# A change to a kernel

A Trainium2 kernel in Tile. Each change is traced through the code before it is run; then its result is given, and at the end why.

## The inputs

From the reference program:

~~~python
D_MODEL = 1024
BATCH = 1
SEQ = 128
DEPTH = 1
DEC_BATCH = 1
DEC_SEQ = 1024
PAST_LEN = 128
GRID_W = 64
S5_WIDTH = 512
S5_GROUP = 16
S5_GROUPS = S5_WIDTH // S5_GROUP
S5_STATE = 64
FFT_WIDTH = D_MODEL - S5_WIDTH
FFT_GROUPS = 4
FFT_GROUP = FFT_WIDTH // FFT_GROUPS
N_BRANCH = 2
IN_WIDTH = S5_WIDTH + FFT_WIDTH + N_BRANCH * D_MODEL
_FF_RAW = -(-8 * D_MODEL // 3)
D_FF = -(-_FF_RAW // 256) * 256
N_MOD = 6
EPS = 1e-6
kernel_name = "hybrid_s5_fnet_flow_step"
_drawn_inputs = setup_inputs
def setup_inputs(seed: int = 0) -> dict:
    key = jax.random.key(seed)
    ks = iter(jax.random.split(key, 40))
    f32 = jnp.float32
    D, G, P, H = D_MODEL, S5_GROUPS, S5_STATE, S5_GROUP
    def nrm(shape, scale):
        return jax.random.normal(next(ks), shape, f32) * scale
    lam_im_base = jnp.pi * jnp.arange(P, dtype=f32)
    return {
        "x_prompt": nrm((BATCH, SEQ, D), 1.0),
        "x_sample": nrm((DEC_BATCH, DEC_SEQ, D), 1.0),
        "state_s5": nrm((DEC_BATCH, DEPTH, 2, 2, G, P), 0.5),
        "c": nrm((DEC_BATCH, D), 1.0),
        "c_ctx": nrm((D,), 1.0),
        "norm1_g": 1.0 + nrm((DEPTH, D), 0.02),
        "norm2_g": 1.0 + nrm((DEPTH, D), 0.02),
        "w_ada": nrm((DEPTH, D, N_MOD * D), 0.5 * D ** -0.5),
        "b_ada": nrm((DEPTH, N_MOD * D), 0.01),
        "w_in": nrm((DEPTH, D, IN_WIDTH), D ** -0.5),
        "s5_lambda_re": -0.5 + nrm((DEPTH, 2, G, P), 0.01),
        "s5_lambda_im": lam_im_base + nrm((DEPTH, 2, G, P), 0.01),
        "s5_log_step": jax.random.uniform(next(ks), (DEPTH, 2, G), f32,
                                          math.log(1e-3), math.log(1e-1)),
        "s5_b_re": nrm((DEPTH, 2, G, P, H), (2 * H) ** -0.5),
        "s5_b_im": nrm((DEPTH, 2, G, P, H), (2 * H) ** -0.5),
        "s5_c_re": nrm((DEPTH, 2, G, H, P), P ** -0.5),
        "s5_c_im": nrm((DEPTH, 2, G, H, P), P ** -0.5),
        "s5_d": nrm((DEPTH, S5_WIDTH), 1.0),
        "w_glu": nrm((DEPTH, S5_WIDTH, S5_WIDTH), S5_WIDTH ** -0.5),
        "b_glu": nrm((DEPTH, S5_WIDTH), 0.01),
        "w_proj_s5": nrm((DEPTH, S5_WIDTH, D), S5_WIDTH ** -0.5),
        "w_proj_fft": nrm((DEPTH, FFT_WIDTH, D), FFT_WIDTH ** -0.5),
        "w_out": nrm((DEPTH, D, D), D ** -0.5),
        "w_ffn_gate": nrm((DEPTH, D, D_FF), D ** -0.5),
        "w_ffn_up": nrm((DEPTH, D, D_FF), D ** -0.5),
        "w_ffn_down": nrm((DEPTH, D_FF, D), D_FF ** -0.5),
        "final_norm_g": 1.0 + nrm((D,), 0.02),
    }
def setup_inputs(seed=0):
    import zlib
    import numpy as np
    out = dict(_drawn_inputs(seed))
    spreads = {}
    factors = {'norm1_g': 8.499,
     'norm2_g': 8.0,
     'b_ada': 3.057,
     's5_lambda_re': 20.035,
     's5_c_re': 3.328,
     's5_c_im': 3.293,
     'w_glu': 2.888,
     'b_glu': 64.0,
     'final_norm_g': 7.606}
    for name, (base, spread) in spreads.items():
        noise = np.random.default_rng([zlib.crc32(name.encode()), seed]).standard_normal(out[name].shape)
        drawn = base * np.exp(spread * noise) if base else spread * noise
        out[name] = __import__('jax').numpy.asarray(drawn.astype(out[name].dtype))
    for name, factor in factors.items():
        out[name] = (out[name] * factor).astype(out[name].dtype)
    return out
~~~

## The kernel

This version passes the check below. Parts that the changes do not touch are left out, as marked.

~~~python
import math
from contextlib import ExitStack
import numpy as np
import concourse.bass as bass
import concourse.tile as tile
from concourse import mybir
from concourse._compat import with_exitstack
F32 = mybir.dt.float32
F32R = mybir.dt.float32r
I32 = mybir.dt.int32
AF = mybir.ActivationFunctionType
ALU = mybir.AluOpType
PSUM = bass.MemoryType.PSUM
DRAM = bass.MemoryType.DRAM
D = 1024
NS = 1024
NP = 128
TOK = NS + NP
CH = 384
NCH = TOK // CH
NSV = "SSSVVVSSS"
KT = D // 128
FF = 2816
NF = FF // 128
G, P, H = 32, 64, 16
T = 8
CP, CS = NP // T, NS // T
CC = CP + CS
GQ = 4
GU = 8
NB = G // GQ
# ... lines 32 to 35 left out
NSG = 4
NW = 3
# ... lines 38 to 40 left out
NWH = 6
# ... lines 42 to 55 left out
def tile_flow_step(ctx: ExitStack, tc: tile.TileContext, a, o):
    nc = tc.nc
    V, S, PL, PE, SY = nc.vector, nc.scalar, nc.gpsimd, nc.tensor, nc.sync
    def open_pool(name, bufs=1, side="left", space=None):
        kw = {} if space is None else {"space": space}
        if space is DRAM:
            return tc.alloc_tile_pool(name=name, bufs=bufs, **kw)
        return tc.alloc_tile_pool(name=name, bufs=bufs, side=side, reuse_waits="tile", **kw)
    dram = open_pool("dram", space=DRAM)
    cst = open_pool("cst")
    wr = open_pool("wr")
# ... lines 67 to 71 left out
    def load(pool, name, src, shape, tag=None, dt=F32, eng=None, bufs=None):
        t = pool.tile(shape, dt, tag=tag or name, name=name, bufs=bufs)
        (eng or SY).dma_start(out=t, in_=src)
        return t
    def f32(ap):
        return ap.bitcast(F32)
    def half(src, name, eng=None, pool=None, bufs=4):
        w = (pool or wr).tile([128, 2, 512], F32R, tag="wh", bufs=bufs, name="wh_" + name)
        S.copy(out=w[:, 0], in_=src)
        (eng or PL).tensor_tensor(w[:, 1], src, f32(w[:, 0]), ALU.subtract)
        return w
    def weight(src, name, eng=None, pool=None):
        st = wr.tile([128, 1024], F32, tag="ws", bufs=2, name="ws_" + name)
        SY.dma_start(out=st, in_=src)
# ... lines 86 to 107 left out
    S.activation(out=cs[:, :, 0:2], in_=cT, func=AF.Silu)
# ... lines 109 to 112 left out
        S.activation(out=t, in_=v, func=AF.Sqrt)
        V.reciprocal(out=r, in_=t)
# ... lines 115 to 123 left out
                box["ps"] = aux_tile(f"ada{b}")
# ... lines 125 to 139 left out
    def ada_vec(pool, mod, kk, get, gain=None):
        def done(bb, mp):
# ... lines 142 to 151 left out
            else:
                V.scalar_tensor_tensor(res, pm3, 1.0,
                                       gain[:, 4 * bb:4 * bb + 4].unsqueeze(2).to_broadcast([128, 4, 2]),
                                       ALU.add, ALU.mult)
        return [st for bb in range(2)
                for st in ada_steps(pool, 2 * mod + bb, kk, get, lambda mp, bb=bb: done(bb, mp))]
    def ada_rows(pool, mod, kk, get, put):
        selb = load(pool, "selb", a["selb"], [128, 256])
        def done(b, mp):
            for g in range(2):
                ps = aux_tile(f"gps{mod}_{b}{g}")
                PE.matmul(ps, selb[:, 128 * g:128 * g + 128], mp, start=True, stop=True)
                put(g, 512 * b, ps)
        return [st for bb in range(2)
                for st in ada_steps(pool, 2 * mod + bb, kk, get, lambda mp, bb=bb: done(bb, mp))]
    def wa_ring(pool, kk, bufs):
        return lambda name: pool.tile([128, kk, 512], F32, tag="wa", bufs=bufs, name=name)
    ab0 = open_pool("ab0")
    pwa = open_pool("pwa")
    pSt = open_pool("pSt")
# ... lines 172 to 183 left out
    def norm_tr(t, ii=range(3)):
        if ii[0] == 0:
            xnT.append(pa.tile([128, KT, CH], F32, tag="xnT", bufs=3, name=f"xnT{t}"))
        for i in ii:
            tt = 3 * t + i
            for hh in range(2):
                ps = mm_tile(f"tr{tt}_{hh}")
# ... lines 191 to 195 left out
                if hh:
                    S.copy(out=dst, in_=src)
                else:
                    V.tensor_copy(dst, src)
    hs = [ab0.tile([128, 2, KT, CH], F32R, tag=f"h{t}", name=f"h{t}") for t in range(2)]
    def h_split(t, k, eng):
        src, hi, lo = xnT[t][:, k, :], hs[t][:, 0, k, 0:CH], hs[t][:, 1, k, 0:CH]
        S.copy(out=hi, in_=src)
        last[t] = eng.tensor_tensor(lo, src, f32(hi), ALU.subtract).ins
# ... lines 205 to 208 left out
    def h_chunk(t, ks=range(KT)):
        if t == 2 and ks[0] == 0:
            hs.append(abc.tile([128, 2, KT, CH + 2], F32R, tag="h2", name="h2"))
            S.copy(out=hs[2][:, 0, :, CH:CH + 2], in_=mods[0])
            V.tensor_tensor(hs[2][:, 1, :, CH:CH + 2], mods[0], f32(hs[2][:, 0, :, CH:CH + 2]), ALU.subtract)
        runs = [(0, CH, 0)] if t < 2 else [(0, 256, 0), (256, CH, 1)]
        for k in ks:
            for (c0, c1, g) in runs:
                V.tensor_scalar(xnT[t][:, k, c0:c1], xnT[t][:, k, c0:c1], mods[1][:, k, g:g + 1], None, ALU.mult)
# ... lines 218 to 220 left out
    g1T = cst.tile([128, KT], F32, tag="g1T", name="g1T")
# ... lines 222 to 227 left out
    def mmh(ps, w, t, k, first, last):
        w, wsl = w[k // 4], slice(128 * (k % 4), 128 * (k % 4) + 128)
        ps, hi, lo = ps[:, 0:CH + 2 * (t == 2)], hs[t][:, 0, k, :], hs[t][:, 1, k, :]
# ... lines 231 to 233 left out
    def proj_half(w, t, name, hf, ps=None):
        ps = ps or mm_tile(name)
        for k in range(4 * hf, 4 * hf + 4):
            mmh(ps, w, t, k, k == 0, k == KT - 1)
        return ps
    pwu = open_pool("pwu", side="right")
    pw = open_pool("pw", side="right")
    uss = {}
    for q in (1, 0, 3, 2):
        uss[q] = pw.tile([128, T, CC], F32, tag=f"us{q}", name=f"us{q}")
    def evac_u(q, t, ps):
        us = uss[q]
        if t < 2:
            S.copy(out=us[:, ::-1, CP + 48 * t:CP + 48 * t + 48], in_=ps[:, 0:CH].rearrange("p (c s) -> p s c", s=T))
# ... lines 248 to 250 left out
        S.activation(out=us[:, ::-1, CP + 96:CC], in_=ps[:, 0:256].rearrange("p (c s) -> p s c", s=T),
                     func=AF.Identity, bias=ub[:, 0:1])
        S.activation(out=us[:, ::-1, 0:CP], in_=ps[:, 256:CH].rearrange("p (c s) -> p s c", s=T),
                     func=AF.Identity, bias=ub[:, 1:2])
        V.tensor_scalar(us[:, :, CP:CP + 96], us[:, :, CP:CP + 96], ub[:, 0:1], None, ALU.add)
# ... lines 256 to 258 left out
        SY.dma_start(out=sel2, in_=a["sel2"])
        SY.dma_start(out=g1T, in_=a["g1T"])
# ... lines 261 to 264 left out
    def load_s5():
        for n_, z in (("log_step", "lst"), ("lam_re", "lre"), ("lam_im", "lim")):
            sp[z] = load(pSt, z, a[n_], [128, G])
    def proj_unit(w, t, name):
        ps = mm_tile(name)
        for k in range(KT):
            mmh(ps, w, t, k, k == 0, k == KT - 1)
        return ps
    def u_unit(q, t):
        evac_u(q, t, proj_unit(wu[q], t, f"u{q}_{t}"))
# ... lines 275 to 307 left out
    def st(name, shape, bufs=None):
        return pS.tile(shape, F32, tag=name, name=name, bufs=bufs)
    def tt_(name, shape=(128, G), bufs=None):
# ... lines 311 to 315 left out
    def vexp(x, out, nm):
        n_, r_, p_, e_ = tt_(nm + "n"), tt_(nm + "r"), tt_(nm + "p"), tt_(nm + "e")
        i_ = pSt.tile([128, G], I32, tag=nm + "i", name=nm + "i")
        PL.tensor_scalar(n_, x, 1.4426950408889634, 12582912.0, ALU.mult, ALU.add)
        PL.tensor_scalar(n_, n_, 12582912.0, None, ALU.subtract)
# ... lines 321 to 336 left out
    PL.tensor_scalar(n_, n_, 12582912.0, None, ALU.subtract)
# ... lines 338 to 361 left out
    Ak = tt_("Ak", (128, 2, 9, G))
    Fk = tt_("Fk", (128, 2, T, G))
    t1 = tt_("t1", (128, 2, 8, G))
    t2 = tt_("t2", (128, 2, 8, G))
    fin, h0 = st("fin", [128, 2, G]), st("h0", [128, 2, G])
    s1_, s2_ = fin.unsqueeze(2), h0.unsqueeze(2)
# ... lines 368 to 371 left out
    def cmul(out, x, br, bi, n, t1=t1, t2=t2):
        sh = [128, 2, n, G]
        PL.tensor_tensor(t1[:, :, 0:n], x, br.unsqueeze(1).unsqueeze(1).to_broadcast(sh), ALU.mult)
        PL.tensor_tensor(t2[:, :, 0:n], x, bi.unsqueeze(1).unsqueeze(1).to_broadcast(sh), ALU.mult)
        PL.tensor_tensor(out[:, 0], t1[:, 0, 0:n], t2[:, 1, 0:n], ALU.subtract)
# ... lines 377 to 379 left out
    fr2 = st("f", [128, 2, G])
# ... lines 381 to 383 left out
    V.reciprocal(out=den, in_=q1)
# ... lines 385 to 387 left out
    PL.tensor_scalar(nr, Ak[:, 0, 1, :], 1.0, None, ALU.subtract)
# ... lines 389 to 392 left out
    PL.tensor_tensor(fr2[:, 0], q1, den, ALU.mult)
    PL.tensor_tensor(q1, ni, lre, ALU.mult)
    PL.tensor_tensor(q2, nr, lim, ALU.mult)
    PL.tensor_tensor(q1, q1, q2, ALU.subtract)
    PL.tensor_tensor(fr2[:, 1], q1, den, ALU.mult)
    fA = st("fA", [128, 2, NB, T, GQ])
    cmul(Fk, Ak[:, :, 0:8], fr2[:, 0], fr2[:, 1], T)
    Aw = st("Aw", [128, 2, T, G])
    NL = 7
    Sg = st("Sg", [128, 3, NL, G])
# ... lines 403 to 407 left out
    g2T = load(cst, "g2T", a["g2T"], [128, KT])
    SY.dma_start(out=h0, in_=a["h0"])
    dq = load(pS, "dq", a["dq"], [128, 8])
    eyeq = load(pS, "eyeq", a["eyeq"], [128, H])
    def in_unit(j0, nm, piece, out, func):
        for f in range(2):
            w = weight(a["w_in"][j0 + f], f"{nm}{f}", eng=V)
            sh = psh.tile([128, 2], F32, tag="sh", bufs=2, name=f"sh{f}_{nm}")
            for t in (2, 0, 1):
                ps, dst = proj_unit(w, t, f"{nm}{f}_{t}"), piece(f, t)
                if t == 2:
                    S.copy(out=sh, in_=ps[:, CH:CH + 2])
# ... lines 420 to 424 left out
    Ud, Kd, Yd = [], [], []
# ... lines 426 to 432 left out
    with tc.issue_after(last[1]):
        V.tensor_copy(Aw[0:64], Ak[0:64, :, 1:9])
        V.tensor_copy(Aw[64:128], Ak[64:128, :, 8:0:-1])
        for ri in range(2):
            for rows, ts in ((slice(0, 64), slice(None)), (slice(64, 128), slice(None, None, -1))):
                V.tensor_copy(fA[rows, ri], Fk[rows, ri, ts].rearrange("p t (q g) -> p q t g", g=GQ))
    pSt.release()
    pwa.release()
    abc = open_pool("abc")
    psh = open_pool("psh")
    ft = psh.tile([128, 6, 128], F32, tag="ft", name="ft")
    fad = dram.tile([NB * T, 3, GQ, 128], F32, tag="fad", name="fad")
# ... lines 445 to 447 left out
    S.copy(out=ft[:, 0:2], in_=ps_[:, 0:256])
    S.activation(out=ft[:, 2:4], in_=ps_[:, 256:512], func=AF.Copy, scale=-1.0)
    S.copy(out=ft[:, 4:6], in_=ps_[:, 256:512])
    for b in range(2):
        for z in range(3):
            SY.dma_start(out=fad[32 * b:32 * b + 32, z], in_=ft[:, 2 * z + b])
    h_chunk(2)
    u_unit(3, 1)
    u_unit(2, 2)
    u_unit(3, 2)
    u_unit(0, 2)
    u_unit(1, 2)
    for q in range(4):
        ud = dram.tile([T, H, GU * CC], F32, tag=f"ud{q}", name=f"ud{q}")
        SY.dma_start(out=ud.rearrange("s h (g c) -> (h g) s c", g=GU), in_=uss[q])
        Ud.append(ud)
        Yd.append(dram.tile([T, H, GU * CC], F32, tag=f"yd{q}", name=f"yd{q}"))
    for q in range(NB):
        Kd.append(dram.tile([H, GQ, 240], F32, tag=f"kd{q}", name=f"kd{q}"))
# ... lines 467 to 480 stand in the diff
                                          ap=[[n3, T], [0, H], [1, n3]]))
        Bt = q5.tile([128, 2, GQ * 128], F32, tag="Bt", bufs=2, name=f"Bt{q}")
# ... lines 483 to 495 stand in the diff
        def bp(par, ri):
            return par[:, ri].unsqueeze(2).to_broadcast(sh)
        def v4(t, ri):
# ... lines 499 to 534 stand in the diff
                                        ps[:, 112:128], ALU.mult, ALU.add).ins
        kd = Kd[q]
        for g4 in range(4):
            SY.dma_start(out=kd[:, g4::4, :], in_=KX[32 * g4:32 * g4 + 16])
        Tm = q5.tile([128, GQ, 128], F32, tag="T", bufs=2, name=f"T{q}")
        win = bass.AP(tensor=kd.tensor, offset=kd.offset,
                      ap=[[16, T], [GQ * 240, H], [240, GQ], [1, 128]])
        SY.dma_start(out=Tm, in_=win)
        with tc.issue_after(i_):
            V.tensor_tensor(Gt, FA_[:, 0:1].to_broadcast([128, 2, GQ * 128]), Bt, ALU.mult)
# ... lines 545 to 555 stand in the diff
            for g0 in range(0, GQ, 2):
                ng = 2
                ps = aux_tile(f"v{q}_{ri}{g0}")
                for g in range(ng):
                    PE.matmul(ps[:, CC * g:CC * g + CC], Win[:, ri, 128 * (g0 + g):128 * (g0 + g) + 128],
                              U[:, g0 + g, :], start=True, stop=True)
                v = ps[:, 0:CC * ng].rearrange("p (g c) -> p g c", g=ng)
                xg = X[:, ri, g0:g0 + ng]
                S.copy(out=xg[0:64, :, 1:CC + 1], in_=v[0:64])
                S.copy(out=xg[64:128, :, CP + 1:CC + 1], in_=v[64:128, :, CC - 1:CP - 1:-1])
                S.copy(out=xg[64:128, :, 1:CP + 1], in_=v[64:128, :, CP - 1::-1])
        def step(lv, dst, src):
            m = dst.shape[3]
            shp = [128, 2, GQ, m]
            A, B = (q5.tile([128, 2, GQ, CC // 2], F32, tag=f"{z}{q % 2}", name=f"{z}{q}_{lv}_{m}")[:, :, :, 0:m] for z in ("ta", "tb"))
            V.tensor_tensor(A, src, Sc[:, 0, lv, gs].unsqueeze(1).unsqueeze(3).to_broadcast(shp), ALU.mult)
            V.tensor_tensor(B, src, Sg[:, :, lv, gs].unsqueeze(3).to_broadcast(shp), ALU.mult)
            V.tensor_tensor(dst, dst, A, ALU.add)
            V.tensor_tensor(dst, dst, B[:, ::-1], ALU.add)
        for lv in range(4):
            d = 1 << lv
            step(lv, X[:, :, :, 2 * d:CC + 1:2 * d], X[:, :, :, d:CC + 1 - d:2 * d])
        V.tensor_copy(fin[:, :, gs], X[:, :, :, CP])
        V.tensor_copy(X[:, :, :, CP], h0[:, :, gs])
        for lv in range(4, 7):
            d = 16 << (lv - 4)
            step(lv, X[:, :, :, CP + d:CC:16], X[:, :, :, CP:CC - d:16])
        for lv in (3, 2, 1, 0):
            d = 1 << lv
            step(lv, X[:, :, :, 3 * d:CC + 1:2 * d], X[:, :, :, 2 * d:CC + 1 - d:2 * d])
        return U, X
    def s5_out(q, W, Tm, U, X):
        Xo = q5.tile([128, 2, GQ, CC], F32, tag="Xo", name=f"Xo{q}")
        S.copy(out=Xo[0:64], in_=X[0:64, :, :, 0:CC])
        S.copy(out=Xo[64:128, :, :, 0:CP], in_=X[64:128, :, :, CP - 1::-1])
        S.copy(out=Xo[64:128, :, :, CP:CC], in_=X[64:128, :, :, CC - 1:CP - 1:-1])
        ys = q5.tile([128, GQ, CC], F32, tag="gty", name=f"ys{q}")
        for g0 in range(0, GQ, 2):
            ng = 2
            ps = aux_tile(f"y{q}_{g0}")
            for g in range(ng):
                gg = g0 + g
                pg = ps[:, CC * g:CC * g + CC]
                PE.matmul(pg, Tm[:, gg, :], U[:, gg, :], start=True, stop=False)
                PE.matmul(pg, W[:, 0, 128 * gg:128 * gg + 128], Xo[:, 0, gg, :], start=False, stop=False)
                PE.matmul(pg, W[:, 1, 128 * gg:128 * gg + 128], Xo[:, 1, gg, :], start=False, stop=True)
            S.copy(out=ys[:, g0:g0 + ng, :], in_=ps[:, 0:CC * ng].rearrange("p (g c) -> p g c", g=ng))
        u0 = GQ * q % GU
        SY.dma_start(out=Yd[GQ * q // GU].rearrange("s h (g c) -> (s h) g c", g=GU)[:, u0:u0 + GQ, :], in_=ys)
    SG = []
    UF = []
    def gate(p):
        fu, j0 = (AF.Sigmoid, 8 + 2 * p) if p < 8 else (AF.Identity, 2 * p - 12)
        dst = [dram.tile([128, TOK], F32, tag=f"ind{j0 + f}", name=f"ind{j0 + f}") for f in range(2)]
        (SG if p < 8 else UF).extend(dst)
        def piece(f, t):
            return q5.tile([128, CH], F32, tag="sg", bufs=NSG, name=f"in{j0 + f}_{t}")
        in_unit(j0, f"g{p}", piece, lambda f, t, t_: S.dma_start(out=dst[f][:, CH * t:CH * t + CH], in_=t_), fu)
# ... lines 614 to 624 stand in the diff
            gate(ORD[q])
        if q == NB - 1:
            for p in ORD[NB:]:
                gate(p)
        s5_out(q, pre[q][0], pre[q][2], *run_[q])
        if q < NB - 2:
# ... lines 631 to 636 stand in the diff
        return pf.tile([128, TOK], F32, tag="uf", bufs=NUF, name=f"uf{g}")
    Fq = load(pf, "Fq", a["fF"], [128, 128])
    uft = [uf_tile(g) for g in range(2)]
    for g in range(2):
        SY.dma_start(out=uft[g], in_=UF[g])
    Ct = [load(pf, f"Ct{i}", a["fC"][i], [128, 258]) for i in range(4)]
    St = [load(pf, f"St{i}", a["fS"][i], [128, 257]) for i in range(4)]
    c512 = load(pf, "c512", a["f512"], [1, 258])
    C1 = load(pf, "C1", a["fC1"], [128, 128])
    S1 = load(pf, "S1", a["fS1"], [128, 128])
    VPc = pf.tile([128, 5, 256], F32, tag="VPc", name="VPc")
    VPs = pf.tile([128, 5, 256], F32, tag="VPs", name="VPs")
    VPn = pf.tile([128, 5, 4], F32, tag="VPn", name="VPn")
    V5c = pf.tile([1, 260], F32, tag="V5c", name="V5c")
    V.memset(VPs, 0.0)
    u512 = pf.tile([128, 4], F32, tag="u512", name="u512")
    def fft_rows(g):
        uf = uft[g]
        ue = pf.tile([128, 512], F32, tag="ue", bufs=2, name=f"ue{g}")
        uo = pf.tile([128, 512], F32, tag="uo", bufs=2, name=f"uo{g}")
        V.tensor_tensor(ue[:, 1:512], uf[:, 1:512], uf[:, 1023:512:-1], ALU.add)
        V.tensor_tensor(uo[:, 1:512], uf[:, 1:512], uf[:, 1023:512:-1], ALU.subtract)
# ... lines 659 to 662 left out
        for lt in range(4):
            rows = slice(256 * (lt % 2) + lt // 2, 256 * (lt % 2) + 256, 2)
            PE.matmul(pv[:, 65 * lt:65 * lt + 65], ue[:, rows], Fq[:, 0:65], start=True, stop=True)
            PE.matmul(pv[:, 260 + 63 * lt:323 + 63 * lt], uo[:, rows], Fq[:, 65:128], start=True, stop=True)
# ... lines 667 to 670 left out
        S.copy(out=VPc[:, 0:4, 64 * g:64 * g + 64], in_=pe4[:, :, 0:64])
        V.tensor_copy(VPn[:, 0:4, g:g + 1], pe4[:, :, 64:65])
        V.tensor_copy(VPs[:, 0:4, 64 * g + 1:64 * g + 64], po4)
        S.copy(out=VPc[:, 4, 64 * g:64 * g + 64], in_=pp[:, 0:64])
        V.tensor_copy(VPn[:, 4, g:g + 1], pp[:, 64:65])
        V.tensor_copy(VPs[:, 4, 64 * g + 1:64 * g + 64], pp[:, 65:128])
        S.copy(out=V5c[:, 64 * g:64 * g + 64], in_=pp[0:1, 128:192])
# ... lines 678 to 684 left out
    psh.release()
    abc.release()
    ab0.release()
    pz = open_pool("pz")
# ... lines 689 to 703 left out
    S.copy(out=nod, in_=nb[0:4, 0:256])
    S.copy(out=ny[:, 256:257], in_=na[0:4, 256:257])
    V.tensor_tensor(ny[:, 0:256], na[0:4, 0:256], nod, ALU.add)
    V.tensor_tensor(ny[:, 512:256:-1], na[0:4, 0:256], nod, ALU.subtract)
    S.copy(out=ny[:, 516:644], in_=nb[0:4, 256:384])
    for p in range(2):
        cs_ = slice(128 * p, 128 * p + 128)
        ev, od, oo, pp = mm_tile(f"ev{p}"), mm_tile(f"od{p}"), mm_tile(f"oo{p}"), aux_tile(f"fp{p}")
        for h in range(2):
            PE.matmul(od[:, 0:256], VPc[:, 2 + h, cs_], Ct[2 + h][:, 0:256], start=(h == 0), stop=(h == 1))
        for h in range(2):
            PE.matmul(oo[:, 0:255], VPs[:, h, cs_], St[h][:, 1:256], start=(h == 0), stop=(h == 1))
        for h in range(2):
            PE.matmul(oo[:, 255:511], VPs[:, 2 + h, cs_], St[2 + h][:, 1:257], start=(h == 0), stop=(h == 1))
        for h in range(2):
            PE.matmul(ev[:, 0:257], VPc[:, h, cs_], Ct[h][:, 0:257], start=(h == 0), stop=False)
        PE.matmul(ev[:, 0:257], V5c[:, cs_], c512[:, 0:257], start=False, stop=True)
        PE.matmul(pp[:, 0:128], VPc[:, 4, cs_], C1, start=True, stop=True)
        PE.matmul(pp[:, 128:256], VPs[:, 4, cs_], S1, start=True, stop=True)
        osb = pf.tile([128, 640], F32, tag="osb", bufs=1, name=f"osb{p}")
        S.copy(out=osb[:, 0:256], in_=od[:, 0:256])
        S.copy(out=osb[:, 256:511], in_=oo[:, 0:255])
        S.copy(out=osb[:, 512:640], in_=pp[:, 128:256])
        V.tensor_tensor(slo[:, 1:256], oo[:, 255:510], osb[:, 256:511], ALU.add)
        V.tensor_tensor(shi[:, 1:256], oo[:, 255:510], osb[:, 256:511], ALU.subtract)
        V.tensor_copy(slo[:, 256:257], oo[:, 510:511])
        V.tensor_tensor(alo[:, 0:256], ev[:, 0:256], osb[:, 0:256], ALU.add)
        V.tensor_tensor(ahi, ev[:, 0:256], osb[:, 0:256], ALU.subtract)
        V.tensor_copy(alo[:, 256:257], ev[:, 256:257])
        dp = pf.tile([128, 2, 644], F32, tag="dp", bufs=2, name=f"dp{p}")
        for v, op in ((0, ALU.subtract), (1, ALU.add)):
# ... lines 735 to 737 left out
        def emit_yf(kt, v):
# ... lines 739 to 741 left out
            for dst, src in segs:
                S.copy(out=dst[:, 0], in_=src)
                PL.tensor_tensor(dst[:, 1], src, f32(dst[:, 0]), ALU.subtract)
# ... lines 745 to 751 left out
        def tile(self, shape, dt, tag, bufs, name):
            t_ = pf.tile([128, 512], F32, tag={"adab": "uo", "modp": "ue"}[tag], bufs=2, name=name)
            return t_[0:1] if tag == "adab" else t_
# ... lines 755 to 760 left out
    pg = open_pool("pg", side="right")
# ... lines 762 to 764 left out
    for q in range(4):
        zt = pg.tile([128, T, CC], F32, tag="zt", bufs=2, name=f"zt{q}")
        SY.dma_start(out=zt, in_=Yd[q].rearrange("s h (g c) -> (h g) s c", g=GU))
        S.activation(out=z32[:, q, 0:NS].rearrange("p (c s) -> p s c", s=T), in_=zt[:, :, CP:CC],
                     func=AF.Gelu_apprx_tanh)
        S.activation(out=z32[:, q, NS:TOK].rearrange("p (c s) -> p s c", s=T), in_=zt[:, :, 0:CP],
                     func=AF.Gelu_apprx_tanh)
        for t in range(NCH):
            zs = z32[:, q, CH * t:CH * t + CH]
            S.copy(out=zc[t][:, 0, q], in_=zs)
            V.tensor_tensor(zc[t][:, 1, q], zs, f32(zc[t][:, 0, q]), ALU.subtract)
    wgl = [weight(a["w_glu"][jj], f"glu{jj}") for jj in range(2)]
    for t in range(NCH):
        z2.append(pz.tile([128, 2, 4, CH], F32R, tag="z", bufs=4, name=f"z2_{t}"))
        for j in range(4):
            ps = mm_tile(f"glu{j}_{t}")
            for k in range(4):
                c0 = 512 * (j % 2) + 128 * k
                mm3(ps[:, 0:CH], wgl[j // 2], c0, zc[t], (slice(None), k, slice(None)),
                    k == 0, k == 3)
            sgz = pg.tile([128, CH], F32, tag="sgz", bufs=2, name=f"sgz{j}_{t}")
            S.activation(out=sgz, in_=ps[:, 0:CH], func=AF.Sigmoid, bias=bglu[:, j:j + 1])
            V.tensor_tensor(sgz, sgz, z32[:, j, CH * t:CH * t + CH], ALU.mult)
            S.copy(out=z2[t][:, 0, j], in_=sgz)
            V.tensor_tensor(z2[t][:, 1, j], sgz, f32(z2[t][:, 0, j]), ALU.subtract)
    pg.release()
    pf.release()
    pgb = open_pool("pgb", side="right")
    gb2_ = pgb.tile([128, 2, D], F32, tag="gb", name="gb2")
    gb2 = [gb2_[:, 0], gb2_[:, 1]]
    pm0 = open_pool("pm0", side="right")
    pM = open_pool("pM", side="right")
    mc = [[pm0.tile([128, KT, CH], F32R, tag=f"m0{v}", name=f"m0{v}") for v in "ab"]]
    for t in range(1, NCH):
        m_ = pM.tile([128, 2, KT, CH], F32R, tag=f"m{t}", name=f"m{t}")
        mc.append([m_[:, 0], m_[:, 1]])
    get_wa = wa_ring(pM, 2, 2)
    pm_ = open_pool("pm", side="right")
# ... lines 803 to 808 left out
    g5d = dram.tile([2, D], F32, tag="g5d", name="g5d")
    def put2(g, c0, ps):
        S.copy(out=gb2[g][:, c0:c0 + 512], in_=ps)
    bg += ada_rows(pm_, 2, 2, get_wa, put2)
    def proj_pair(j):
        nonlocal nsl
        w = weight(a["w_pj"][j], f"pj{j}")
        for t in range(NCH):
            cs_ = slice(CH * t, CH * t + CH)
            sl = []
            for v in range(2):
                sl.append(sgc[:, nsl % 8, :])
                nsl += 1
                SY.dma_start(out=sl[v], in_=SG[8 * v + j][:, cs_])
            p1_, p2_ = mm_tile(f"p1_{j}_{t}"), mm_tile(f"p2_{j}_{t}")
            for k in range(4):
                mm3(p1_[:, 0:CH], w, 128 * k, z2[t], (slice(None), k, slice(None)),
                    k == 0, k == 3)
            for k in range(4):
                mm3(p2_[:, 0:CH], w, 512 + 128 * k, yf, (slice(None), k, cs_),
# ... lines 829 to 833 left out
            if j == KT - 1 and t == NCH - 1:
                V.tensor_copy(hi, sl[0])
            else:
                S.copy(out=hi, in_=sl[0])
            V.tensor_tensor(lo, sl[0], f32(hi), ALU.subtract)
            for _ in range(1 + (nsl % 12 != 0) * XBG):
                if bg:
                    bg.pop(0)()
    for j in range(KT):
        proj_pair(j)
    run(bg)
    pm_.release()
    pz.release()
    wr.release()
    wr = open_pool("wrB")
    pTA = open_pool("pTA")
    TA = pTA.tile([128, 5 * TW], F32R, tag="TA", name="TA")
    psp.release()
    psp = pst_ = open_pool("psB", space=PSUM)
    TAv = TA.rearrange("p (t v b k c) -> p t v b k c", t=5, v=2, b=7, k=4)
    x1d = dram.tile([9, 128, D], F32, tag="x1d", name="x1d")
    pss, xns = {}, {}
    pss_ = open_pool("pss")
    HK = (0, 0, 1, 1, 2, 1, 1, 0)
    def weight_ws(src, name, n=1024):
        st = wr.tile([128, n], F32, tag="ws", bufs=NWS, name="ws_" + name)
        SY.dma_start(out=st, in_=src)
        return st
    def split(src, name, eng=None, pool=None):
        w = (pool or wr).tile([128, 2, src.shape[-1]], F32R, tag="wh", bufs=6 if pool else NWH, name="wh_" + name)
# ... lines 864 to 876 stand in the diff
                    p = pss[t][i][n]
                    PE.matmul(p, mc[t][0][:, k, ts_], w[n][:, 0], start=(k == 0), stop=False)
                    PE.matmul(p, mc[t][0][:, k, ts_], w[n][:, 1], start=False, stop=False)
                    PE.matmul(p, mc[t][1][:, k, ts_], w[n][:, 0], start=False, stop=(k == KT - 1))
            for _ in range(HK[k]):
                if hooks:
                    hooks.pop(0)()
    scr = {}
    def scratch(pool, t):
        if t == 0:
            scr[0] = [pool.tile([128, KT * CH], F32, tag=f"m0{v}", name=f"scr0{v}") for v in "ab"]
        else:
            s_ = pool.tile([128, 2 * KT * CH], F32, tag=f"m{t}", name=f"scr{t}")
            scr[t] = [s_[:, 0:KT * CH], s_[:, KT * CH:]]
    def slot(t, i, n=1):
        return scr[t][i // 3][:, 1024 * (i % 3):1024 * (i % 3 + n)]
    HBS = (0, 0, 0, 0, 1, 0, 2, 0, 3)
    XS = (2, 0, 2, 2, 1, 0, 2, 0, 2)
    def out_norm(t):
        A, X = {}, {}
# ... lines 897 to 899 left out
        def load_x(i):
            tt = 3 * t + i
            X[i] = slot(XS[tt], 3) if XS[tt] < 2 else wr.tile([128, D], F32, tag="fsA", name=f"xr{tt}")
            SY.dma_start(out=X[i], in_=a["x"][128 * tt:128 * tt + 128, :])
        def evac(i):
            tt = 3 * t + i
            for n in range(2):
                ns = slice(512 * n, 512 * n + 512)
# ... lines 908 to 911 left out
        for i in range(3):
            tt = 3 * t + i
            x, xn = X[i], A[i]
            for n in range(2):
                ns = slice(512 * n, 512 * n + 512)
# ... lines 917 to 925 left out
    def h2_hooks(t):
        hbs = {}
        def half(i, hh):
# ... lines 929 to 952 left out
            if hh == 1:
                V.tensor_tensor(hb[:, 4], hb[:, 0], hb[:, 1], ALU.subtract)
                V.tensor_tensor(hb[:, 6], hb[:, 2], hb[:, 0], ALU.subtract)
                V.tensor_tensor(hb[:, 5], hb[:, 2], hb[:, 4], ALU.subtract)
                V.tensor_tensor(hb[:, 7], hb[:, 5], hb[:, 3], ALU.subtract)
                if tt == 5:
                    late.append(lambda: store(hb, tt))
                else:
                    store(hb, tt)
        def store(hb, tt):
            tv = TAv[:, tt] if tt < 5 else subs["B"][0][:, tt - 5]
            S.copy(out=tv[:, 0], in_=hb[:, 1:8])
            for eng, b0, b1 in ((V, 0, 4), (PL, 4, 7)) if tt < 6 else ((V, 0, 5), (PL, 5, 7)):
                eng.tensor_tensor(tv[:, 1, b0:b1], hb[:, b0 + 1:b1 + 1], f32(tv[:, 0, b0:b1]), ALU.subtract)
# ... lines 967 to 975 left out
    pM.release()
    pT = open_pool("pT", side="right")
# ... lines 978 to 982 left out
    psp.release()
    B11, B22, B21, T1, T2, T3, T4 = range(7)
    ffd = dram.tile([NF, 128, TOK], F32, tag="ffd", name="ffd")
# ... lines 986 to 988 left out
    def open_sub(s, pools, tpool, tag=None):
# ... lines 990 to 993 left out
        if tag:
            t_ = tpool.tile([128, KT * CH], F32, tag=tag, name="fst" + s)
# ... lines 996 to 1002 left out
    LO, HI = slice(0, 512), slice(512, 1024)
# ... lines 1004 to 1010 left out
    def ffn_unit(p, kind, which, hooks=()):
        hooks = list(hooks)
        gate_ = kind == "g"
        src = a["w_g"] if gate_ else a["w_u"]
# ... lines 1015 to 1025 left out
        s1 = wr.tile([128, 512], F32, tag="S1", name="s1_" + nm)
# ... lines 1027 to 1031 left out
        def product(w, tb, z):
            for s in which:
                tv, nt, _ = subs[s]
# ... lines 1035 to 1037 left out
                for k in range(4):
                    ks = slice(128 * k, 128 * k + 128)
# ... lines 1040 to 1043 left out
            if hooks:
                with ExitStack() as es:
                    for i_ in ev.values() if p else ():
                        es.enter_context(tc.issue_after(i_))
                    hooks.pop(0)()
        def ve(*x):
            ev["V"] = V.tensor_tensor(*x).ins
        def sc(**x):
            ev["S"] = S.copy(**x).ins
# ... lines 1053 to 1066 left out
        h = split(a11, nm + "a11", le(0))
        PL.tensor_tensor(s1, a21, a22, ALU.add)
        PL.tensor_tensor(a21, a21, a11, ALU.subtract)
        PL.tensor_tensor(a11, s1, a11, ALU.subtract)
        product(h, B11, "Z")
        each(lambda s, b, t, fs: sc(out=t[:, 0], in_=b["Z"]))
        h = split(a11, nm + "s2", le(1))
        product(h, T2, "W")
        each(lambda s, b, t, fs: ve(t[:, 0], t[:, 0], b["W"], ALU.add))
        h = split(a21, nm + "s3", le(2))
        product(h, T3, "X")
        each(lambda s, b, t, fs: ve(t[:, 1], t[:, 0], b["X"], ALU.subtract))
        h = split(s1, nm + "s1", le(3))
# ... lines 1080 to 1082 left out
        h = split(a12, nm + "a12", le(4))
        PL.tensor_tensor(a12, a12, a11, ALU.subtract)
        product(h, B21, "Z")
        put(0, 1, "Z")
        h = split(a22, nm + "a22", le(5))
        product(h, T4, "X")
        each(lambda s, b, t, fs: ve(t[:, 2], t[:, 0], b["X"], ALU.subtract))
        put(1, 1, 2)
        h = split(a12, nm + "s4", le(6))
# ... lines 1092 to 1094 left out
        if not gate_:
            for s in which:
                _, nt, c0 = subs[s]
                st_ = dict(out=ffd[2 * p:2 * p + 2, :, c0:c0 + 128 * nt].rearrange("f p c -> p f c"),
                           in_=fsl[s].rearrange("p f t e c -> p f (t e c)"))
                if p == NF // 2 - 1:
                    last_st.append(st_)
# ... lines 1102 to 1105 left out
    ps1 = open_pool("psF1", space=PSUM)
    pst_ = open_pool("psT", space=PSUM, side="right")
    open_sub("A", {z: ps1 for z in "ZWXY"}, wr)
    def ada5():
        pa_ = [pst_.tile([128, 512], F32, tag="ad", bufs=2, name=f"ad{b}") for b in range(2)]
        box = {}
        def slot_(name):
            return wr.tile([128, 2, 512], F32, tag="wh", bufs=NWH, name=name)
# ... lines 1114 to 1126 left out
        def rows():
            mp, rw = slot_("mp5"), slot_("row5")
            for b in range(2):
                S.copy(out=mp[:, b], in_=pa_[b])
                ps = pst_.tile([128, 512], F32, tag="ad", bufs=2, name=f"ad5r{b}")
                PE.matmul(ps[0:2], sel2, mp[:, b], start=True, stop=True)
                S.copy(out=rw[0:2, b], in_=ps[0:2])
            SY.dma_start(out=g5d.rearrange("g (b c) -> g b c", b=2), in_=rw[0:2])
        return [bias] + [lambda b=b, hh=hh: step(b, hh) for b in range(2) for hh in range(4)] + [rows]
    hk, no = h2_hooks(2), (lambda: None)
    a5 = ada5()
    def take(n, h=None):
        st_ = [a5.pop(0) for _ in range(n)]
# ... lines 1140 to 1147 left out
    pst_.release()
    ps2 = open_pool("psF2", space=PSUM)
    open_sub("B", {z: ps2 for z in "ZWXY"}, pm0, "m0a")
    ad = {m: dram.tile([7, 128, 2, 512], F32, tag=f"ad{m}", name=f"ad{m}") for m in range(STD[0])}
    stg = pm0.tile([128, 3, 2, 512], F32R, tag="m0b", name="stg")
    nstg = 0
    def a_steps(m):
        a_ = {f"{f}{z}": ra[m][:, f, h] for f in range(2) for z, h in (("L", LO), ("H", HI))}
        def comb(out, x, y, op=ALU.subtract):
            V.tensor_tensor(a_[out], a_[x], a_[y], op)
        def p6():
            comb("0H", "0H", "1H", ALU.add)
            comb("0L", "0H", "0L")
        def one(ki):
            nonlocal nstg
            src = a_[dict(P1="0L", P2="1L", P6="0L", P7="0L", P4="1H", P5="0H", P3="1L")[KEYS[ki]]]
            st_ = stg[:, nstg % 3]
            nstg += 1
            S.copy(out=st_[:, 0], in_=src)
            V.tensor_tensor(st_[:, 1], src, f32(st_[:, 0]), ALU.subtract)
# ... lines 1168 to 1171 left out
        p7a, p7b = (lambda: comb("1L", "1L", "0L")), (lambda: comb("0L", "1H", "0L"))
# ... lines 1173 to 1184 left out
    ps2.release()
    ps1.release()
    pss_.release()
    pTA.release()
# ... lines 1189 to 1196 left out
    AT, BT, PT, raws, araw, wraw = {}, {}, {}, {}, {}, {}
    pR = pE = pW = None
    def ringed(kind, shape, dt, tag, n, tag2, n2, name):
# ... lines 1200 to 1203 left out
        return wr.tile(shape, dt, tag=tag, bufs=n, name=name)
# ... lines 1205 to 1210 left out
    def split2(w, src, eng=None):
        S.copy(out=w[:, 0], in_=src)
# ... lines 1213 to 1255 left out
        SY.dma_start(out=pr, in_=ffd[2 * m:2 * m + 2][:, :, NS:TOK].rearrange("f p c -> p f c"))
# ... lines 1257 to 1270 left out
            B = wr.tile([128, 2, 512], F32R, tag="wh" if ki < 6 else "ftA", bufs=NWH if ki < 6 else 1, name=f"B0{key}")
# ... lines 1272 to 1274 left out
        BT[m, key] = split2(B, bsrc, V)
# ... lines 1276 to 1281 left out
        BT[m, (k, n)] = split2(b_new(f"B{m}{k}{n}"), bsrc, V)
    def bank(z, name):
        return psp.tile([128, 2, 512], F32, tag=z, name=name)
    def prods(ps, terms, first, last=True):
# ... lines 1286 to 1290 left out
    def prod(ps, ms, key, r, first):
        for p in range(2):
            c0 = 256 * r + 128 * p
            prods(ps[:, p], [(AT[m, key][:, :, c0:c0 + 128], BT[m, key]) for m in ms], first)
    def prodp(ps, ms, key, f, first, stop=True):
# ... lines 1296 to 1299 left out
    def add_to(dst, ps, first=False):
# ... lines 1301 to 1304 left out
    def block(bi, step):
# ... lines 1306 to 1309 left out
        U = [bank("Z", f"U0{bi}"), bank("W", f"U1{bi}")]
# ... lines 1311 to 1350 left out
        Z = bank("Z", f"Zp{bi}")
# ... lines 1352 to 1385 left out
        S.activation(out=sq, in_=ACC[:, tt, HI if h else LO], func=AF.Square, accum_out=ss9[:, tt, h:h + 1])
# ... lines 1387 to 1402 left out
    def quad1(ps, i, j, r, p):
        c0 = 256 * r + 128 * p
# ... lines 1405 to 1534 left out
def _layout(i):
# ... lines 1536 to 1558 left out
    rows = []
# ... lines 1560 to 1574 left out
    for n in "bc":
        ri = []
# ... lines 1577 to 1600 left out
~~~

## The check

Each version is built for the chip and then run in the instruction-level simulator with its race detector on. The run must end, and the outputs must be finite and agree with the reference within bounds. A version can fail by a data race, a semaphore race, a deadlock, NaN or inf, wrong values, a read of memory that it has not written, or a refusal by the build. The simulator fills memory that was never written with NaN and refuses most reads of bytes that still belong to an earlier tile. Tile gives a tile its slot at its first write; tiles of one tag take their slots in the order in which the code first writes them, while other ready work may be reordered; a deadlock over slots is found when the kernel is built.

## Change 1, to the kernel above

~~~diff
--- before.py
+++ after.py
@@ -467,14 +467,24 @@
     pw.release()
     pwu.release()
     pa.release()
+    pbb = open_pool("pbb", side="right")
+    BP = pbb.tile([128, 2, G, H], F32, tag="BP", name="BP")
+    SY.dma_start(out=BP, in_=a["b_p"])
+    CP_ = pbb.tile([128, 2, G, H], F32, tag="CP", name="CP")
+    SY.dma_start(out=CP_, in_=a["c_p"])
+    BB = pbb.tile([128, 2, G * H + H], F32, tag="BB", name="BB")
+    BT = pbb.tile([128, 2, G, H], F32, tag="BT", name="BT")
+    b4 = BB[:, :, 0:G * H].rearrange("p r (g h) -> p r g h", g=G)
+    PL.memset(BB[:, :, G * H:], 0.0)
+    PL.tensor_scalar(CP_[:, 1], CP_[:, 1], -1.0, None, ALU.mult)
+    for ri in range(2):
+        fb = [fr2[:, r].unsqueeze(2).to_broadcast([128, G, H]) for r in range(2)]
+        PL.tensor_tensor(b4[:, ri], BP[:, ri], fb[0], ALU.mult)
+        PL.tensor_tensor(BT[:, ri], BP[:, 1 - ri], fb[1], ALU.mult)
+        PL.tensor_tensor(b4[:, ri], b4[:, ri], BT[:, ri], ALU.subtract if ri == 0 else ALU.add)
     q5 = open_pool("q5", side="right")
     tabs = {}
     def s5_load(q):
-        gs = slice(GQ * q, GQ * q + GQ)
-        Bp = q5.tile([128, 2, GQ, H], F32, tag="Bp", bufs=2, name=f"Bp{q}")
-        SY.dma_start(out=Bp, in_=a["b_p"][:, :, gs, :])
-        Cp = q5.tile([128, 2, GQ, H], F32, tag="Cp", bufs=2, name=f"Cp{q}")
-        SY.dma_start(out=Cp, in_=a["c_p"][:, :, gs, :])
         FA_ = q5.tile([128, 3, GQ * 128], F32, tag="FA", bufs=2, name=f"FA{q}")
         n3, n2 = 3 * GQ * 128, 2 * GQ * 128
         SY.dma_start(out=FA_, in_=bass.AP(tensor=fad.tensor, offset=fad.offset + T * n3 * q,
@@ -483,13 +493,13 @@
         b_t = a["b_t"]
         SY.dma_start(out=Bt, in_=bass.AP(tensor=b_t.tensor, offset=b_t.offset + n2 * q,
                                          ap=[[0, T], [NB * n2, H], [1, n2]]))
-        tabs[q] = (Bp, Cp, FA_, Bt)
+        tabs[q] = (FA_, Bt)
     def s5_prep(q):
         gs = slice(GQ * q, GQ * q + GQ)
         if q + 1 < NB:
             s5_load(q + 1)
-        Bp, Cp, FA_, Bt = tabs.pop(q)
-        V.tensor_scalar(Cp[:, 1], Cp[:, 1], -1.0, None, ALU.mult)
+        FA_, Bt = tabs.pop(q)
+        Cp = CP_[:, :, gs]
         sh = [128, GQ, T, H]
         def bt(tab, ri):
             return tab[:, ri, :, gs].rearrange("p t g -> p g t").unsqueeze(3).to_broadcast(sh)
@@ -499,36 +509,24 @@
             return t[:, ri].rearrange("p (g t h) -> p g t h", g=GQ, t=T)
         W = q5.tile([128, 2, GQ * 128], F32, tag="W", bufs=NW, name=f"W{q}")
         Gt = q5.tile([128, 2, GQ * 128], F32, tag="G", bufs=NG, name=f"G{q}")
-        Wt = q5.tile([128, 2, GQ * 128], F32, tag="Wt", name=f"Wt{q}")
         for ri in range(2):
             V.tensor_tensor(v4(W, ri), bt(Aw, 0), bp(Cp, ri), ALU.mult)
-            V.tensor_tensor(v4(Wt, ri), bt(Aw, 1), bp(Cp, 1 - ri), ALU.mult)
-            V.tensor_tensor(W[:, ri], W[:, ri], Wt[:, ri], ALU.subtract if ri else ALU.add)
-        return gs, Bp, Cp, W, Gt, FA_, Bt
-    def s5_prep2(q, gs, Bp, Cp, W, Gt, FA_, Bt):
-        bb = q5.tile([128, 3, 2, GQ * H + H], F32, tag="bb", name=f"bb{q}")
-        b4 = bb[:, :, :, 0:GQ * H].rearrange("p v r (g h) -> p v r g h", g=GQ)
-        bt1 = q5.tile([128, 240], F32, tag="KX", name=f"bt1{q}")[:, 0:2 * GQ * H].rearrange("p (r g h) -> p r g h", r=2, g=GQ)
-        shb = [128, GQ, H]
-        V.memset(bb, 0.0)
-        for ri in range(2):
-            fb = [fr2[:, r, gs].unsqueeze(2).to_broadcast(shb) for r in range(2)]
-            V.tensor_tensor(b4[:, 0, ri], Bp[:, ri], fb[0], ALU.mult)
-            V.tensor_tensor(bt1[:, ri], Bp[:, 1 - ri], fb[1], ALU.mult)
-            V.tensor_tensor(b4[:, 0, ri], b4[:, 0, ri], bt1[:, ri],
-                            ALU.subtract if ri == 0 else ALU.add)
-        V.tensor_copy(bb[0:64, 1], bb[0:64, 0])
-        V.tensor_copy(bb[64:128, 2], bb[64:128, 0])
+            V.tensor_tensor(v4(Gt, ri), bt(Aw, 1), bp(Cp, 1 - ri), ALU.mult)
+            V.tensor_tensor(W[:, ri], W[:, ri], Gt[:, ri], ALU.subtract if ri else ALU.add)
+        return gs, Cp, W, Gt, FA_, Bt
+    def s5_prep2(q, gs, Cp, W, Gt, FA_, Bt):
         KX = q5.tile([128, GQ // 4, 240], F32, tag="KX", name=f"KX{q}")
         for aa in range(GQ // 4):
             ps = aux_tile(f"kx{q}_{aa}")
-            for v, cs_ in ((2, slice(0, 112)), (0, slice(112, 128)), (1, slice(128, 240))):
+            for v, rows, cs_ in ((2, slice(64, 128), slice(0, 112)), (0, slice(0, 128), slice(112, 128)),
+                                 (1, slice(0, 64), slice(128, 240))):
                 for ri in range(2):
                     for g4 in range(4):
                         g = 4 * aa + g4
-                        src = (Cp[:, ri, g], W[:, ri, 128 * g:128 * g + 112],
-                               W[:, ri, 128 * g + 16:128 * g + 128])[v]
-                        PE.matmul(ps[32 * g4:32 * g4 + 32, cs_], bb[:, v, ri, H * g:H * g + 32], src,
+                        src = (Cp[:, ri, g], W[0:64, ri, 128 * g + 16:128 * g + 128],
+                               W[64:128, ri, 128 * g:128 * g + 112])[v]
+                        c0 = H * (GQ * q + g)
+                        PE.matmul(ps[32 * g4:32 * g4 + 32, cs_], BB[rows, ri, c0:c0 + 32], src,
                                   start=(ri == 0), stop=(ri == 1), skip_group_check=True)
             S.copy(out=KX[:, aa], in_=ps[:, 0:240])
             i_ = V.scalar_tensor_tensor(KX[:, aa, 112:128], eyeq, dq[:, GQ // 4 * q + aa:GQ // 4 * q + aa + 1],
@@ -545,11 +543,16 @@
             V.tensor_tensor(FA_[:, 1:3], FA_[:, 1:3], Bt[:, ::-1], ALU.mult)
             V.tensor_tensor(Gt, Gt, FA_[:, 1:3], ALU.add)
         return W, Gt, Tm
+    Us = {}
+    def u_load(q):
+        if q >= NB:
+            return
+        Us[q] = q5.tile([128, GQ, CC], F32, tag="U", bufs=3, name=f"U{q}")
+        u0 = GQ * q % GU
+        SY.dma_start(out=Us[q], in_=Ud[GQ * q // GU].rearrange("s h (g c) -> (s h) g c", g=GU)[:, u0:u0 + GQ, :])
     def s5_run(q, Win):
         gs = slice(GQ * q, GQ * q + GQ)
-        U = q5.tile([128, GQ, CC], F32, tag="U", bufs=2, name=f"U{q}")
-        u0 = GQ * q % GU
-        SY.dma_start(out=U, in_=Ud[GQ * q // GU].rearrange("s h (g c) -> (s h) g c", g=GU)[:, u0:u0 + GQ, :])
+        U = Us.pop(q)
         X = q5.tile([128, 2, GQ, CC + 1], F32, tag="X", bufs=2, name=f"X{q}")
         V.memset(X[:, :, :, 0:1], 0.0)
         for ri in range(2):
@@ -614,11 +617,14 @@
     def prep(q):
         return s5_prep2(q, *s5_prep(q))
     s5_load(0)
+    u_load(0)
+    u_load(1)
     pre, run_ = [prep(0)], []
     gate(ORD[0])
     pre.append(prep(1))
     run_.append(s5_run(0, pre[0][1]))
     for q in range(NB):
+        u_load(q + 2)
         if q < NB - 1:
             run_.append(s5_run(q + 1, pre[q + 1][1]))
         if q:
@@ -631,6 +637,7 @@
             pre.append(prep(q + 2))
     SY.dma_start(out=o["fin"], in_=fin)
     q5.release()
+    pbb.release()
     pS.release()
     pf = open_pool("pf", side="right")
     def uf_tile(g):
@@ -864,13 +871,23 @@
         S.copy(out=w[:, 0, :], in_=src)
         (eng or PL).tensor_tensor(w[:, 1, :], src, f32(w[:, 0, :]), ALU.subtract)
         return w
+    wlo = dram.tile([KT, 2, 128, 512], F32, tag="wlo", name="wlo")
     def out_mm(t, hooks=()):
         hooks = list(hooks)
         pss[t] = [[psp.tile([128, 512], F32, tag="mm", bufs=8, name=f"o{t}_{i}{n}") for n in range(2)]
                   for i in range(3)]
         for k in range(KT):
             raw = weight_ws(a["w_out"][k], f"out{t}_{k}")
-            w = [split(raw[:, 512 * n:512 * n + 512], f"out{t}_{k}{n}", PL if n and t < 2 else V) for n in range(2)]
+            w = []
+            for n in range(2):
+                rn = raw[:, 512 * n:512 * n + 512]
+                if t == 0:
+                    w.append(split(rn, f"out{t}_{k}{n}", PL if n else V))
+                    SY.dma_start(out=wlo[k, n], in_=f32(w[n][:, 1]))
+                else:
+                    w.append(wr.tile([128, 2, 512], F32R, tag="wh", bufs=NWH, name=f"wh_out{t}_{k}{n}"))
+                    SY.dma_start(out=f32(w[n][:, 1]), in_=wlo[k, n])
+                    S.copy(out=w[n][:, 0], in_=rn)
             for i in range(3):
                 ts_ = slice(128 * i, 128 * i + 128)
                 for n in range(2):
~~~

### Trace

1. The hunks, in order.
   - (a) Pool `pbb` on the right holds `BP`, `CP_`, `BB` [128,2,528] and `BT`. GpSimd builds `BB` from `BP` and `fr2` and negates `CP_[:, 1]`. The per-q loads of `Bp` and `Cp` go.
   - (b) `tabs` holds two tiles and `Cp` becomes a slice of `CP_`.
   - (c) Tile `Wt` goes and `Gt` is scratch. Tile `bb`, its memset and its two half copies go. The `kx` matmuls read row halves of `BB` and `W`.
   - (d) `u_load` issues the `U` loads early, tag `U`, 3 slots.
   - (e) Calls to `u_load` are added around the q loop.
   - (f) `pbb.release()` stands between those of `q5` and `pS`.
   - (g) DRAM tile `wlo` keeps the low halves of `w_out` from t=0 for t=1 and t=2.

2. Who writes `BB` before its first read? Columns 512..527 come from `PL.memset`. Columns 0..511 come from `b4[:, ri]` for ri 0 and 1. For ri=0 the value is BP[0]*fr[0] - BP[1]*fr[1]; for ri=1 it is BP[1]*fr[0] + BP[0]*fr[1]. The old code had the same signs. The slice in `kx` starts at `c0 = 16*(4q+g)`: 0 for q=0, g=0; 272 for q=4, g=1; 496 for q=7, g=3, ending at 528, exactly the width. All bytes are written and in bounds.

3. Does the slice of the wider `BB` alter rows that matter? Each `kx` matmul has 32 output rows, of which the upper 16 now hold the next group's product, even where the old code had zeros at g=3. The store reads `KX[32 * g4:32 * g4 + 16]`, so those rows are dropped.

4. `CP_[:, 1]` is negated once over all 32 groups, where each q used to negate its own copy. No q negates again, so the sign is right for q=0, 3 and 7. The GpSimd operands are all SBUF, so the rule against GpSimd on PSUM is not touched. GpSimd follows its own writes from `b4` to `BT` and back; each operation keeps partition p with partition p, and Tile adds the semaphores.

5. `Gt` as scratch: Vector writes it through `v4(Gt, ri)` and reads it into `W`, and later `V.tensor_tensor(Gt, FA_..., Bt, ALU.mult)` overwrites all of it. No one needs the product afterwards. Its first write moves from `s5_prep2` to `s5_prep` of the same q, so the order of `G` tiles is unchanged. That place closes.

6. The row halves: v=2 reads `BB[64:128]` with `W[64:128, ...]`, and v=1 reads `BB[0:64]` with `W[0:64, ...]`. Both operands start on one partition, 64 or 0, and the outputs start at 32*g4, which are legal tile positions. Could two row tiles write one bank together? The Trainium skill's PSUM page reports a collision when two different row tiles write one bank and quadrant at the same time. For g4=0 the sequence is v=2 (rows 64..127), v=0 (rows 0..127), v=1 (rows 0..63). The v=0 matmuls cover every row of the same column strip and stand between the two halves, so the halves of one quadrant do not meet directly. How a 64-row and a 128-row tile next to each other are treated is not stated there, so some doubt remains.

7. `start=(ri == 0)` clears bits over the bank in the written quadrant. In quadrant g4 the groups run v=2 ri 0,1, then v=0 ri 0,1, then v=1 ri 0,1, each complete before the next opens. No partial sum is lost.

8. Are the columns of `W` taken by each half unchanged? The old tuple, indexed by v, is
   - v=1: `W[:, ri, 128 * g:128 * g + 112]`, t = 0..6, against `bb[:, 1]`, nonzero on rows 0..63;
   - v=2: `W[:, ri, 128 * g + 16:128 * g + 128]`, t = 1..7, against `bb[:, 2]`, nonzero on rows 64..127.

   The new tuple is
   - v=1: `W[0:64, ri, 128 * g + 16:128 * g + 128]`, t = 1..7;
   - v=2: `W[64:128, ri, 128 * g:128 * g + 112]`, t = 0..6.

   The row halves agree with v, but the column ranges have changed places.

9. Is that made up for elsewhere? `V.tensor_copy(Aw[0:64], Ak[0:64, :, 1:9])` gives rows 0..63 the powers 1..8 at t = 0..7. `Ak[64:128, :, 8:0:-1]` gives rows 64..127 the powers 8..1. Neither line is in the diff, and `v4(W, ri)` keeps t outside h, 16 columns per t.
   - v=1 fills KX columns 128..239, blocks 8..14, whose centre is block 7 (columns 112..127, `Cp` itself, power 0). Block 8 needs power 1. Old: t=0, power 1. New: t=1, power 2; the last block 14 gets power 8 in place of 7.
   - v=2 fills columns 0..111, blocks 0..6. Block 6 needs power 1. Old: t=7, power 1. New: t=6, power 2; block 0 gets power 8 in place of 7.

   The window `ap=[[16, T], [GQ * 240, H], [240, GQ], [1, 128]]` still takes the Toeplitz matrix with a 16-column shift per position, so it does not correct this.

10. The effect reaches the output: `Tm` goes into `PE.matmul(pg, Tm[:, gg, :], U[:, gg, :], start=True, stop=False)` for all 32 groups and both directions. Each off-diagonal lag within an 8-step chunk uses one power of lambda-bar too many. `s5_lambda_im` reaches about 63*pi and the step up to 0.1, so one extra power turns many states by a large phase, and `s5_c` is scaled by over 3. The values stay finite but y is clearly different, and it flows through GLU, projection and both outputs of tokens. The error is not rounding.

11. The `U` ring: U0, U1 and U2 fill 3 slots. `u_load(3)` at q=1 needs U0 free, whose last reader is `s5_out(0)`, emitted in the q=0 pass; that reader waits for nothing behind U3 on the sync queue. In the middle, U5 at q=3 follows `s5_out(2)`. At q=6 and 7 `u_load` returns at once. No cycle.

12. `wlo`: t=0 writes all 8 x 2 blocks from `w[n][:, 1]`, and t=1,2 read `wlo[k, n]` later, with Tile ordering the DRAM tile. The high half is again `S.copy` of the same raw block, so high plus low agrees.

13. Space: `pbb` adds 4096*3 + 4224 = 16512 bytes, `U` adds 2304, and `Bp`/`Cp` 2048, `Wt` 4096 and `bb` 1920 go, a net 10752 bytes per partition. The total at that point cannot be formed from the printed lines. Releases `q5`, `pbb`, `pS` run in reverse of opening.

14. Weighing: the exchanged column ranges in step 8 are certain on every schedule and give finite, wrong intra-chunk kernels. The 64-row tiles in one bank and the space growth are only possible faults. The forecast is a run that ends with outputs outside the bounds.

Verdict before the run: it gives wrong values (chance of passing: 4 in 100).

### Result

The version failed with a data race.

~~~text
PsumBankConflict: PSUM bank conflict (core 0): PE WRITE(kx0_0_1243) and the earlier PE WRITE(kx0_0_1243) both use PSUM bank 0, partitions 0-31, and nothing orders them: the earlier instruction is PE instruction #478 and engine PE is only synchronized with PE instructions through #416. PSUM collision: two Tensor Engine matmuls from different row tiles (stationary operands at SBUF partitions 64 and 0, tiling mode 64x32) write the same PSUM bank quadrant (partitions 0-31 and 0-31) without ordering. The PE array runs different row tiles of one tiling mode concurrently; on trn2 this is NRT error 1004 (PSUM_COLLISION) at 4 or more fp32 columns per matmul and silently wrong sums at 1-2 columns.
Prior Instruction I-1248 :  PE Matmult wait:S[Pool_49]>=164 out=[dt.float32@kx0_0_1243_set:[[512, 32], [1, 112]]] in=[dt.float32@W0_1234_set+66048:[[1024, 64], [1, 112]], dt.float32@BB_1209_set+68112:[[1056, 64], [1, 32]]] start_tensor_calc=False stop_tensor_calc=True tile_size=(64, 32) tile_position=(64, 0) 
Current Instruction I-1260 :  PE Matmult out=[dt.float32@kx0_0_1243_set+128:[[512, 32], [1, 112]]] in=[dt.float32@W0_1234_set+16:[[1024, 64], [1, 112]], dt.float32@BB_1209_set:[[1056, 64], [1, 32]]] start_tensor_calc=True stop_tensor_calc=False tile_size=(64, 32) tile_position=(0, 0) 
~~~

## Trying a fix

I-1248 is the last v=2 matmul of g4=0: the `BB` offset 68112 = 64*1056 + 528 means row 64, ri=1. I-1260 is the first v=1 matmul, from row 0. Both are 64x32 tiles writing `kx0_0`, bank 0, partitions 0-31, in columns 0..111 and 128..239. The v=0 matmuls between them supply no completion wait, so step 6's separation fails. The new row slices in the `kx` loop set this off. The repair needs separate PSUM tiles for the halves; restoring full rows would undo the change. Writing and copying out v=1 first lets its slot go before `ps` is needed. The message also confirms step 8: W offsets 66048 = 64*1024 + 512 and 16 start at columns 0 and 16, exchanged against the old ranges, so both are corrected.

~~~diff
--- before.py
+++ after.py
@@ -518,16 +518,18 @@
         KX = q5.tile([128, GQ // 4, 240], F32, tag="KX", name=f"KX{q}")
         for aa in range(GQ // 4):
-            ps = aux_tile(f"kx{q}_{aa}")
-            for v, rows, cs_ in ((2, slice(64, 128), slice(0, 112)), (0, slice(0, 128), slice(112, 128)),
-                                 (1, slice(0, 64), slice(128, 240))):
+            for v, rows, cs_ in ((1, slice(0, 64), slice(128, 240)), (2, slice(64, 128), slice(0, 112)),
+                                 (0, slice(0, 128), slice(112, 128))):
+                if v:
+                    ps = aux_tile(f"kx{q}_{aa}{v}")
                 for ri in range(2):
                     for g4 in range(4):
                         g = 4 * aa + g4
-                        src = (Cp[:, ri, g], W[0:64, ri, 128 * g + 16:128 * g + 128],
-                               W[64:128, ri, 128 * g:128 * g + 112])[v]
+                        src = (Cp[:, ri, g], W[0:64, ri, 128 * g:128 * g + 112],
+                               W[64:128, ri, 128 * g + 16:128 * g + 128])[v]
                         c0 = H * (GQ * q + g)
                         PE.matmul(ps[32 * g4:32 * g4 + 32, cs_], BB[rows, ri, c0:c0 + 32], src,
                                   start=(ri == 0), stop=(ri == 1), skip_group_check=True)
-            S.copy(out=KX[:, aa], in_=ps[:, 0:240])
+                if v:
+                    S.copy(out=KX[:, aa, cs_], in_=ps[:, cs_])
             i_ = V.scalar_tensor_tensor(KX[:, aa, 112:128], eyeq, dq[:, GQ // 4 * q + aa:GQ // 4 * q + aa + 1],
                                         ps[:, 112:128], ALU.mult, ALU.add).ins
~~~

The two row tiles no longer share a live PSUM tile, and a reused slot waits for its copy. Columns 0..111 and 128..239 of `KX` come from the copies; the Vector operation fills 112..127 from the v=0 sums. Powers return to 1..7. One more auxiliary tile per q is taken, but the first is released independently of the second. A fault hidden behind the early stop, likely in `wlo` or the GpSimd build of `BB`, is the remaining risk. Chance of passing: 85 in 100.

The patched version passed the check.

The pass bears out both edits together; the exchanged column ranges were never run alone, and nothing ran on a chip. The patch cures the collision and keeps the change's row halves. `aux_tile` stands in left-out lines, so that each call takes a PSUM tile of its own is inferred. The patch also adds a wait that this checker did not ask for: the v=2 copy stands before the v=0 matmuls in one tile, while in the first run those matmuls followed v=2 with no wait and were not reported. Two claims overreach: a real wait could serve instead of "separate PSUM tiles", and "restoring full rows" would undo only part of hunk (c).

## Why change 1 failed

The rule, from the Trainium skill's PSUM page, is that software must synchronize writes of different row tiles to one bank. Queue order, which is all that Tile gives these TensorE writes to one tile, is not enough. Before the change, `bb[:, v, ...]` had all 128 rows, with zeros in the half that v=1 or v=2 did not use, so every `kx` matmul was a full-height row tile.

The second fault has its own rule: each block of `KX` must take the power of lambda-bar equal to its distance from the centre. Rows 0..63 count up with t and rows 64..127 count down, so v=1 takes t = 0..6 and v=2 takes t = 1..7.

A chip raises error 1004 for such writes when they overlap, at four or more columns, and these have 112.

The trace in hindsight. Step 6 went wrong. It asked the right question and then relied on "stand between the two halves, so the halves of one quadrant do not meet directly". That assumed that a full-height matmul orders the row tiles on either side of it, but the printed loop has no wait between `slice(64, 128)` and `slice(0, 64)` on one `ps[32 * g4:32 * g4 + 32, cs_]`. The step noted a doubt, which step 14 ranked as only possible.

Steps 8 and 9 hold: the new tuple gives v=1 the `+ 16` range and v=2 the range from 128*g, the reverse of the old one. It is a second fault that the race stopped short of showing; its wrong values were not run. The patched version restores the old ranges, so it does not have it. Step 3 is slightly too wide: at q=7, g=3 the upper 16 rows still come from the zeroed columns 512..527, and they are dropped as well.

To carry over. When a matmul's operands are cut to part of the partitions, list the row tile of every write to each PSUM bank and quadrant; two different row tiles of one mode need a wait or an explicit drain between them, and a full-height matmul in the queue does not count as either for this checker.
